# A change to a kernel

A Trainium2 kernel in raw Bass. Each change is traced through the code before it is run; then its result is given, and at the end why.

## The inputs

From the reference program:

~~~python
D_MODEL = 1024
BATCH = 1
SEQ = 256
DEPTH = 2
DEC_BATCH = 8
DEC_SEQ = 4
PAST_LEN = 2048
PAGE_SIZE = 128
D_MIX = D_MODEL
D_A = D_MIX // 4
D_B = D_MIX // 4
D_C = D_MIX // 4
D_D = D_MIX - D_A - D_B - D_C
CONV_A_W = 31
CONV_C_W = 3
CHUNK = 128
N_HEADS_B = 4
HD_B = D_B // N_HEADS_B
POOL_WINDOWS = (2, 4, 8, 16)
N_POOL_GROUPS = 4
POOL_GC = D_D // N_POOL_GROUPS
POOL_PAST = 15
D_IN = 2 * D_A + 2 * D_B + 3 * D_C + D_D
SPLIT_POINTS = (D_A, 2 * D_A, 2 * D_A + D_B, 2 * D_A + 2 * D_B, 2 * D_A + 2 * D_B + D_C,
                2 * D_A + 2 * D_B + 2 * D_C, 2 * D_A + 2 * D_B + 3 * D_C)
D_FF = (7 * D_MODEL) // 2
N_EXPERTS = 8
TOP_K = 2
MOE_BLOCK = 128
N_DENSE = (DEPTH + 1) // 2
N_MOE = DEPTH // 2
ALPHA = (2.0 * DEPTH) ** 0.25
BETA = (8.0 * DEPTH) ** -0.25
LN_EPS = 1e-5
kernel_name = "hymba_conv_gmlp_pool_deepnorm_decode"
~~~

The reference program's inputs, by name, type and shape:

~~~text
x_prompt: float32 [1, 256, 1024]
x_sample: float32 [8, 4, 1024]
state_conv_a: float32 [2, 8, 30, 256]
state_conv_c: float32 [2, 8, 2, 256]
state_pool_d: float32 [2, 8, 15, 256]
ln_in_g: float32 [1024]
ln_in_b: float32 [1024]
w_in: float32 [2, 1024, 2048]
conv_a_w: float32 [2, 31, 256]
conv_a_b: float32 [2, 256]
ln_a_g: float32 [2, 256]
ln_a_b: float32 [2, 256]
ln_v_g: float32 [2, 256]
ln_v_b: float32 [2, 256]
w_s: float32 [2, 4, 128, 128]
b_s: float32 [2, 4, 128]
conv_c_w: float32 [2, 3, 256]
w_pool: float32 [2, 4, 64, 64]
pool_scale: float32 [2, 256]
w_out: float32 [2, 1024, 1024]
ln_mix_g: float32 [2, 1024]
ln_mix_b: float32 [2, 1024]
w_ff_gate: float32 [1, 1024, 3584]
w_ff_up: float32 [1, 1024, 3584]
w_ff_down: float32 [1, 3584, 1024]
w_router: float32 [1, 1024, 8]
w_e_gate: float32 [1, 8, 1024, 3584]
w_e_up: float32 [1, 8, 1024, 3584]
w_e_down: float32 [1, 8, 3584, 1024]
ln_ffn_g: float32 [2, 1024]
ln_ffn_b: float32 [2, 1024]
~~~

## The kernel

This version passes the check below. Parts that the changes do not touch are left out, as marked.

~~~python
from contextlib import ExitStack
import numpy as np
import concourse.bass as bass
from concourse import mybir
ALU = mybir.AluOpType
ACT = mybir.ActivationFunctionType
AX_X = mybir.AxisListType.X
F32 = mybir.dt.float32
F32R = mybir.dt.float32r
I32 = mybir.dt.int32
U32 = mybir.dt.uint32
P = 128
DEPTH, D_MODEL, SEQ, DEC_BATCH, DEC_SEQ = 2, 1024, 256, 8, 4
N_SAMPLE = DEC_BATCH * DEC_SEQ
TOKENS = SEQ + N_SAMPLE
KB = D_MODEL // P
# ... lines 17 to 22 left out
D_FF, N_EXPERTS = 3584, 8
# ... lines 24 to 26 left out
TT = 3
# ... lines 28 to 31 left out
SPLIT = 3
FPC = 2
CH = KB * FPC * P
GROUPS = FB // FPC
# ... lines 36 to 41 left out
W = 128
# ... lines 43 to 45 left out
N_ITEMS = N_EXPERTS + MAX_EXTRA + 1
PAIRS = N_EXPERTS // 2
# ... lines 48 to 59 left out
Z_BLOCKS = [2, 3, 0, 1, 6, 7, 4, 5, 14, 15, 12, 13, 8, 9, 10, 11]
# ... lines 61 to 71 left out
    at = 2 * KB + layer * VEC_LAYER
# ... lines 73 to 78 left out
    at = 0
# ... lines 80 to 84 left out
def build(nc, t_in, t_out):
    ctx = ExitStack()
    with ctx:
        def sb(name, shape, dt=F32):
            return ctx.enter_context(nc.sbuf_tensor(name, shape, dt))
        def sem(name):
            return ctx.enter_context(nc.semaphore(name))
# ... lines 92 to 113 left out
        ones = sb("ones", [P, P])
# ... lines 115 to 132 left out
        rstd_tok = sb("rstd_tok", [P, TT])
# ... lines 134 to 139 left out
        bank = [ctx.enter_context(nc.psum_tensor(f"bank{i}", [P, 512], F32)) for i in range(8)]
# ... lines 141 to 148 left out
        at = 0
        acc_a_w, at = part(work, at, MB, TC)
        sig_w, at = part(work, at, MB, TC)
        gv_w, at = part(work, at, MB, TC)
        gu_w, at = part(work, at, MB, TC)
        cc_w, at = part(work, at, MB, TC)
        acc_a, sig, gv, gu, cc = (v[:, :, 0:TOKENS] for v in (acc_a_w, sig_w, gv_w, gu_w, cc_w))
        vn, at = part(work, at, MB, TOKENS)
        sq_s, at = part(work, at, MB, TOKENS)
        acc_c, at = part(work, at, MB, LEN_C)
        sum_a, at = part(work, at, MB, LEN_D)
        sum_b, at = part(work, at, MB, LEN_D)
        v_tok, at = part(work, at, TT, MB * P)
        acc_p, at = part(work, at, MB, SEQ)
        last_prod, at = part(work, at, SEQ)
# ... lines 164 to 187 left out
        at = 0
        gate_e, at = part(work, at, 2, GC)
# ... lines 190 to 196 left out
        h_tok_hi = over_work("h_tok_hi", [P, TT, D_MODEL])
        h_tok_lo = over_work("h_tok_lo", [P, TT, D_MODEL])
        sel = over_work("sel", [P, TT, 2 * W])
        at = 0
# ... lines 201 to 209 left out
        tok_rows = [x_rows[:, 0, :], x_rows[:, 1, :], r_tok[:, 2, :]]
# ... lines 211 to 214 left out
        a_lo = [v[:, 0:GB * W].rearrange("p (f n) -> p f n", f=GB) for v in (ad_lo, odd_lo)]
# ... lines 216 to 219 left out
        at = OWN_AT
        slot_gate, at = part(ybuf, at, 2)
        item_pos, at = part(ybuf, at, TT, N_ITEMS)
        item_gate, at = part(ybuf, at, TT, N_ITEMS)
        logit, at = part(ybuf, at, TT, N_EXPERTS)
        logit_t, at = part(ybuf, at, TOKENS)
        key, at = part(ybuf, at, TT, N_EXPERTS)
        hot, at = part(ybuf, at, 2, TT, N_EXPERTS)
        hot1, hot2 = hot[:, 0, :, :], hot[:, 1, :, :]
        row_stats, at = part(ybuf, at, TT, 12)
        row_mean_var, at = part(ybuf, at, TT, 2)
        less_mean_rstd, at = part(ybuf, at, TT)
        logit_bias, at = part(ybuf, at, TT, N_EXPERTS)
        top_value, at = part(ybuf, at, TT, 8)
        top_index, at = part(ybuf, at, TT, 8)
        top_index = top_index.bitcast(U32)
        top_no, at = part(ybuf, at, TT, 2)
        chosen, at = part(ybuf, at, TT, N_EXPERTS)
        cand_pos, at = part(ybuf, at, TT, CAND)
        cand_gate, at = part(ybuf, at, TT, CAND)
        col, at = part(ybuf, at, 8, TT)
        row_sum, at = part(ybuf, at, 2 * TT)
        less_mean, at = part(ybuf, at, TT)
        sq_sum, at = part(ybuf, at, TT)
        halves, at = part(ybuf, at, TT, 2)
        carrier, at = part(ybuf, at, 3 * TT)
        counts, at = part(ybuf, at, N_EXPERTS)
        is_extra, at = part(ybuf, at, CAND)
        extra_rank, at = part(ybuf, at, CAND)
        picked, at = part(ybuf, at, MAX_EXTRA, CAND)
        tmp, at = part(ybuf, at, max(MAX_EXTRA, CAND) * CAND)
        tab_f, at = part(ybuf, at, 1 + MAX_EXTRA)
        assert at <= KB * TOKENS
        def const(name, dims=None):
            a, n = cst_at(name)
            v = cst[:, a:a + n]
            return v.rearrange("p (a b) -> p a b", a=dims) if dims else v
        ident = const("ident")
        before = const("before")
# ... lines 259 to 284 left out
        st_a, st_c, st_d, st_v, st_y = sem("st_a"), sem("st_c"), sem("st_d"), sem("st_v"), sem("st_y")
        router_set, bias_logits, counts_ready = sem("router_set"), sem("bias_logits"), sem("counts_ready")
        logits_ready, logits_out, logits_turned = sem("logits_ready"), sem("logits_out"), sem("logits_turned")
        r_turned, tok_stats, mix_var, mix_rstd = sem("r_turned"), sem("tok_stats"), sem("mix_var"), sem("mix_rstd")
        mean_rstd_ready, tok_full, x_full = sem("mean_rstd_ready"), sem("tok_full"), sem("x_full")
# ... lines 290 to 295 stand in the diff
        y_rows_free = sem("y_rows_free")
        mix_rows_in = [sem(f"mix_rows_in{t}") for t in range(TT)]
        rows_mixed, y_turned, y_even, y_odd = sem("rows_mixed"), sem("y_turned"), sem("y_even"), sem("y_odd")
        less_mean_done, tok_sq, tok_var = sem("less_mean_done"), sem("tok_sq"), sem("tok_var")
        tok_rstd, tok_normed = sem("tok_rstd"), sem("tok_normed")
        slot_row_ready, x_rows_in = sem("slot_row_ready"), sem("x_rows_in")
        route, exp_done, chosen_ready, pos_ready = (sem("route"), sem("exp_done"),
                                                    sem("chosen_ready"), sem("pos_ready"))
# ... lines 304 to 309 left out
        sel_ready, sel_w_ready, gathered = sem("sel_ready"), sem("sel_w_ready"), sem("gathered")
# ... lines 311 to 326 left out
        for layer in range(DEPTH):
            for j, c in enumerate(Z_CHUNKS):
                stream.append((t_in["w_in"][layer, 0, c], z_ready, 16 * layer + FPC * (j + 1)))
            for j, c in enumerate(OUT_CHUNKS):
                whole.append(len(stream))
                done = (w_out_done, 3 * layer + j + 1) if j < 3 else (proj_ready, KB * (proj_uses + 1))
                stream.append((t_in["w_out"][layer, c, 0], *done))
            proj_uses += 1
            if layer == 0:
# ... lines 336 to 338 left out
                for g in range(GROUPS):
                    done = (down_chunk, FPC * (g + 1)) if g < GROUPS - 1 else (proj_ready, 8 * proj_uses + 8)
                    stream.append((t_in["w_ff_down"][0, g, 0], *done))
# ... lines 342 to 371 left out
        MIX_AT = [13, 15, 18, 21, 29, 31]
        SELECT_AT = [11, 12]
        def in_cuts(stage):
            return KB * ["in", "mix0", "ffn0"].index(stage)
# ... lines 376 to 383 stand in the diff
            xt = t_in["x_t"].rearrange("(k p) t -> p k t", p=P)
            for half in range(2):
                sp.dma_start(h[:, 4 * half:4 * half + 4, :], xt[:, 4 * half:4 * half + 4, :]).then_inc(x_in[half], 16)
            sp.dma_start(vec[:, :], t_in["vec"]).then_inc(vec_in, 16)
# ... lines 388 to 426 left out
        def _(pe):
            mm = nc.tensor.matmul
            def keep_warm(b, n):
                for _ in range(n):
                    mm(bank[b][:, 384:512], ones[:, :], ones[:, :], start=True, stop=True)
            def ln_sums(name, x, sq, ready):
                n, nb = LNS.index(name), LN_BLOCKS[name]
                summed = name in SUMMED
                if summed:
                    use = SUMMED.index(name)
                    if name == "ffn0":
                        pe.wait_ge(r_ready, KB + 1)
                        keep_warm(6, 6)
                    pe.wait_ge(r_summed, (KB - 1) * (use + 1))
                    mm(bank[MEAN_BANK[name]][:, 0:TOKENS], ones[:, :], r_sums[use], start=True, stop=False)
                left = D_ORDER[7] if name[:3] == "mix" else KB - 1
                for b in [left] if summed else range(KB // 2) if name == "in" else range(nb):
                    ready(b)
                    last = mm(bank[MEAN_BANK[name]][:, 0:TOKENS], ones[:, :], x[:, b, :],
                              start=(b == 0 and not summed), stop=(b == nb - 1 or summed))
                if name == "in":
                    pe.wait_ge(x_summed, KB // 2 - 1)
                    last = mm(bank[MEAN_BANK[name]][:, 0:TOKENS], ones[:, :], sq[:, 0, :], start=False, stop=True)
                last.then_inc(ln_mean, 1)
                if name in ("in", "mix0", "ffn0"):
                    keep_warm(4, 12 if name == "in" else 8)
# ... lines 453 to 471 left out
            def w_parts(out, c, at, hi, lo, first, last):
                slot = cut_no(c) % SPLIT
# ... lines 474 to 477 left out
            def z_first_chunk(c0, i, norm=None):
                c = c0 + i
                slot = cut_no(c) % SPLIT
# ... lines 481 to 483 left out
                for turn, (w, x) in enumerate(order):
# ... lines 485 to 490 left out
                    for k in range(KB):
# ... lines 492 to 495 left out
                        for n in range(FPC * i, FPC * (i + 1)):
                            at = k * FPC * P + Z_BLOCKS[n] % FPC * P
                            last = mm(bank[n][:, 0:TC], w_slots[w][:, at:at + P], x_parts[x][:, k, 0:TC],
                                      start=(turn == 0 and k == 0), stop=(turn == 2 and k == KB - 1),
                                      skip_group_check=True)
# ... lines 501 to 522 left out
            def z_block(layer, n, c0):
                if layer == 0 and n == 4:
                    c = c0 + n // FPC
                    slot, at = cut_no(c) % SPLIT, Z_BLOCKS[n] % FPC * P
# ... lines 527 to 542 left out
            def mixer(layer, c0, norm):
# ... lines 544 to 592 left out
                def project(d, j):
                    c = c1 + j
                    for kk in range(FPC):
                        k = Y_ORDER[j * FPC + kk]
                        at = kk * D_MODEL + d * P
                        last = mm(bank[(6 + d) % 8][:, 0:TOKENS], ring[c % SLOTS][:, at:at + P], y[:, k, :],
                                  start=(j == 0 and kk == 0), stop=(j == KB // FPC - 1 and kk == FPC - 1),
                                  skip_group_check=True)
# ... lines 601 to 639 left out
            def dense(c0, norm):
# ... lines 641 to 653 left out
                for g in range(1, GROUPS):
                    for which, ready in ((0, gate_ready), (1, up_ready)):
                        c = c0 + 2 * g + which
                        pe.wait_ge(lo_done, cut_no(c) + 1)
                        for f in range(FPC * g, FPC * (g + 1)):
# ... lines 659 to 664 left out
                            last.then_inc(ready, 1)
# ... lines 666 to 687 left out
            keep_warm(7, 8)
# ... lines 689 to 695 left out
            def turn_rows(half):
                pe.wait_ge(r_ready, 2 * KB + (5 if half else KB))
                for t in range(TT):
                    rows = TILE_ROWS[t]
                    for j in range(4):
                        last = nc.tensor.transpose(bank[TURN_BANKS[half][t]][0:rows, j * P:(j + 1) * P],
# ... lines 702 to 705 left out
            for k in range(KB):
                last = mm(bank[1][0:N_EXPERTS, 0:TOKENS], router_g[:, k, :], r[:, k, :], start=(k == 0), stop=(k == KB - 1))
            last.then_inc(logits_ready, 1)
            pe.wait_ge(router_set, 5)
            keep_warm(7, 3)
# ... lines 711 to 715 left out
            last.then_inc(logits_turned, 1)
            keep_warm(1, 8)
            pe.wait_ge(chosen_ready, 1)
            all_chosen = chosen.rearrange("p t e -> p (t e)")
            mm(bank[7][:, 0:24], before[:, :], all_chosen[:, 0:24], start=True, stop=False, skip_group_check=True)
# ... lines 721 to 744 stand in the diff
                        last = mm(bank[7][:, 300 + 2 * e:302 + 2 * e], sel[:, t, e * W:(e + 1) * W],
                                  row_num[:, t, :], start=(t == 0), stop=(t == TT - 1))
                last.then_inc(row_sums, 1)
            def turn_pair(p, q):
                pe.wait_ge(x_rows_in, 32 * p)
                for k in range(2 * q, 2 * q + 2):
                    for e in range(2):
                        at = k % 2 * 2 * W + e * W
# ... lines 753 to 759 stand in the diff
                            last = mm(bank[4 + k // 4][:, k % 4 * W:(k % 4 + 1) * W],
                                      rows[:, t, k * P:(k + 1) * P], sel[:, t, 0:W],
                                      start=(t == 0 and rows is h_tok_hi), stop=(t == TT - 1 and rows is h_tok_lo))
                    if k % 4 == 3:
                        last.then_inc(gathered, 1)
            def parts(out, hi, lo, w_at, columns, first, last):
                slot = (CUT0 + w_at) % SPLIT
                for n, (x, w) in enumerate(((hi, w_hi), (hi, w_lo), (lo, w_hi))):
# ... lines 768 to 779 stand in the diff
            pe.sem_inc(scattered, (N_EXPERTS - 1) * PARTS)
            for s in (sel_w_ready, sel_turned, scat_ready):
                pe.sem_inc(s, TABLED)
            for s in (y_hi_done, y_lo_done):
                pe.sem_inc(s, 2 * TABLED)
            def item(i, e, x_from, after, x_next=None, tabled=False):
# ... lines 786 to 798 left out
                def turn(g):
                    pe.wait_ge(e_act, i * E_GROUPS + g + 1)
                    for f in range(GB):
                        last = nc.tensor.transpose(bank[6][:, f * W:(f + 1) * W], gate_e[:, g % 2, f * P:(f + 1) * P],
# ... lines 803 to 852 left out
                for q in range(2):
                    for n, (t, half) in enumerate(SCATTERED):
# ... lines 855 to 859 left out
                        last = mm(out, to, y_lo[q][:, 4 * half:4 * half + 4, :], start=False, stop=(q == 1),
                                  skip_group_check=True)
# ... lines 862 to 882 left out
        def _(act):
            A = nc.scalar.activation
            def v_at(name, layer, b):
                a = vec_at(name, layer) + b
                return vec[:, a:a + 1]
            def ln_squares(name, x, sq):
                for b in range(LN_BLOCKS[name]):
                    act.wait_ge(ln_xc, LN_AT[name] + b + 1)
                    A(sq[:, b, :], x[:, b, :], ACT.Square).then_inc(ln_sq, 1)
            def ln_gain(name, x, out, g, bias, func=ACT.Identity):
                for b in range(LN_BLOCKS[name]):
                    act.wait_ge(ln_xn, OUT_AT[name] + b + 1)
                    A(out[:, b, :], x[:, b, :], func, scale=vec[:, g + b:g + b + 1],
                      bias=vec[:, bias + b:bias + b + 1]).then_inc(ln_out, 1)
            def z_out(layer, n, func, *outs):
                act.wait_ge(z_scaled, 16 * layer + n + 1)
                z, bias = z_to[n][:, 0:TOKENS], z_to[n][:, TOKENS:TOKENS + 1]
# ... lines 900 to 905 left out
            def cut(c):
# ... lines 907 to 914 left out
                A(w_hi[n % SPLIT][:, :], ring[c % SLOTS][:, :], ACT.Copy).then_inc(hi_done, 1)
            def bias_parts(bias):
                A(x_hi[:, :, TOKENS:TOKENS + 1], vec[:, bias:bias + KB].unsqueeze(2), ACT.Copy).then_inc(bias_hi, 1)
            def scaled_hi(name, x, g, first=0, last=KB):
                for b in range(first, last):
                    act.wait_ge(ln_xc, LN_AT[name] + b + 1)
                    A(x_hi[:, b, 0:TOKENS], x[:, b, :], ACT.Copy, scale=vec[:, g + b:g + b + 1]).then_inc(in_hi_done, 1)
            def finish(name, g, bias):
                for b in range(KB):
                    act.wait_ge(h_scaled, KB * DEFERRED.index(name) + b + 1)
                    A(h[:, b, :], h[:, b, :], ACT.Identity, scale=vec[:, g + b:g + b + 1],
                      bias=vec[:, bias + b:bias + b + 1]).then_inc(h_done, 1)
            def mixer(layer, c0):
                def first_taps_a():
                    act.wait_ge(z_dve, 6 * layer + 2)
                    for b in range(MB):
                        A(acc_a[:, b, 0:SEQ], ext_a[:, b, 0:SEQ], ACT.Identity, scale=v_at("conv_a_w", layer, b),
                          bias=v_at("conv_a_b", layer, b)).then_inc(first_tap_a, 1)
                def first_taps_c():
                    n_out = LEN_C - PAST_C
                    for b in range(MB):
                        act.wait_ge(z_dve, 6 * layer + 3 + b)
                        A(acc_c[:, b, 0:n_out], ext_c[:, b, 0:n_out], ACT.Copy,
                          scale=v_at("conv_c_w", layer, b)).then_inc(first_tap_c, 1)
# ... lines 939 to 950 left out
                def side_prods(n):
                    tap = DVE_TAPS + n
                    for b in range(MB):
# ... lines 954 to 959 left out
                        A(to, ext_a[:, b, tap:tap + SEQ], ACT.Copy, scale=v_at("conv_a_w", layer, tap * MB + b)).then_inc(side_prod, 1)
# ... lines 961 to 982 left out
                z_out(layer, 11, ACT.Identity, cc[:, 1, :])
                ln_gain(f"v{layer}", gv, vn, vec_at("ln_v_g", layer), vec_at("ln_v_b", layer))
                for b in range(MB):
                    act.wait_ge(mapped_d, 2 * layer + b + 1)
                    A(y[:, 6 + b, :], bank[4 + b][:, 0:TOKENS], ACT.Copy,
                      scale=v_at("pool_scale", layer, b)).then_inc(y_d, 1)
                act.wait_ge(v_turned, 2 * layer + 1)
                A(v_tok[:, 0:2, :], bank[6][:, :].rearrange("p (t n) -> p t n", t=2), ACT.Copy).then_inc(v_tok_act, 1)
                act.wait_ge(v_turned, 2 * layer + 2)
                A(v_tok[0:N_SAMPLE, 2, :], bank[7][0:N_SAMPLE, 0:MB * P], ACT.Copy).then_inc(v_tok_act, 1)
# ... lines 993 to 1023 left out
            def hidden_hi(f):
# ... lines 1025 to 1027 left out
                A(ad_hi[:, f % 2 * TOKENS:(f % 2 + 1) * TOKENS], act_d[:, f, :], ACT.Copy).then_inc(act_hi_done, 1)
            mixer(0, 0)
            scaled_hi("mix0", r, vec_at("ln_mix_g", 0))
            ln_squares("mix0", r, sq_l)
            for g in range(GROUPS):
                for f in range(FPC * g, FPC * (g + 1)):
                    act.wait_ge(gate_scaled, f + 1)
                    A(gate_d[:, f % 2, :], gate_d[:, f % 2, :], ACT.Silu,
                      bias=gate_w[:, f % 2, TOKENS:TOKENS + 1]).then_inc(silu_done, 1)
                cut(DENSE_AT + 2 * g + 3)
                cut(DENSE_AT + 2 * g + 4)
                if g == 1:
                    finish("mix0", vec_at("ln_mix_g", 0), vec_at("ln_mix_b", 0))
# ... lines 1041 to 1052 left out
            scaled_hi("ffn0", r, vec_at("ln_ffn_g", 0))
            ln_squares("ffn0", r, sq_l)
            cut(DOWN_AT + GROUPS + 2)
            mixer(1, DOWN_AT + GROUPS)
            act.wait_ge(st_v, 128)
# ... lines 1058 to 1070 stand in the diff
                    act.wait_ge(x_lo_done, q - 1)
# ... lines 1072 to 1078 stand in the diff
                act.wait_ge(gathered, 4 * p + q + 1)
                A(xs_hi[:, :, 2 * q:2 * q + 2, :], bank[2 + q % 2][:, :].rearrange("p (k e n) -> p e k n", k=2, e=2),
                  ACT.Copy).then_inc(x_hi_done, 1)
            def tokens_full(n, half):
                act.wait_ge(gathered, 4 * PAIRS + 2 * (n - N_EXPERTS) + half + 1)
                for k in range(4):
# ... lines 1085 to 1092 stand in the diff
                act.wait_ge(chunk_done, i * CPI + SPLIT + CPI)
                act.wait_ge(y_rows_free, i + 1)
                for half in range(2):
                    A(y_rows[i % 2][:, 512 * half:512 * half + 512], bank[4 + half][:, :], ACT.Copy).then_inc(y_out, 1)
            def item(i, e, after, x_next=None, n_items=None, tabled=False, held=False):
                for p in range(CPI + 1):
                    for kind, g in before_split(p):
                        if kind == "silu":
# ... lines 1101 to 1103 left out
                            A(gate_e[:, g % 2, :], bank[2 * (g % 2)][:, :], ACT.Silu).then_inc(e_silu, 1)
                        if kind == "parts":
                            act.wait_ge(a_turned, i * E_GROUPS + g + 1)
                            A(a_hi[g % 2], bank[6][:, :].rearrange("p (f n) -> p f n", f=GB),
                              ACT.Copy).then_inc(a_hi_done, 1)
                    if CUT_AHEAD <= p < CPI:
                        item_arrived(act, i, p)
                        act.wait_ge(chunk_done, i * CPI + p + 1)
                        A(w_hi[(CUT0 + p) % SPLIT][:, :], ring[(START + p) % SLOTS][:, :], ACT.Copy).then_inc(hi_done, 1)
# ... lines 1113 to 1117 left out
                def cut_next():
                    for p in range(CUT_AHEAD):
                        item_arrived(act, i + 1, p)
                        act.wait_ge(chunk_done, i * CPI + CPI + p + 1)
                        A(w_hi[(CUT0 + p) % SPLIT][:, :], ring[(START + p) % SLOTS][:, :], ACT.Copy).then_inc(hi_done, 1)
                if n_items is None:
# ... lines 1124 to 1132 left out
                for half in range(2):
                    A(y_hi[e][:, 4 * half:4 * half + 4, :], bank[4 + half][:, :].rearrange("p (k n) -> p k n", k=4),
                      ACT.Copy, scale=slot_gate[:, e:e + 1]).then_inc(y_hi_done, 1)
                if n_items is not None:
# ... lines 1137 to 1140 left out
            for j in range(PAIRS - 1):
# ... lines 1142 to 1148 left out
            for t in range(TT):
                rows = TILE_ROWS[t]
                act.wait_ge(less_mean_done, n_items * TT + t + 1)
                A(ring[t][0:rows, 0:D_MODEL], r_tok[0:rows, t, :], ACT.Square, bias=less_mean[0:rows, t:t + 1],
                  accum_out=sq_sum[0:rows, t:t + 1]).then_inc(tok_sq, 1)
            for b in range(0, KB, 2):
                act.wait_ge(y_turned, b + 1)
                A(h[:, b, :], bank[b][:, 0:TOKENS], ACT.Identity, scale=v_at("ln_ffn_g", 1, b),
                  bias=v_at("ln_ffn_b", 1, b)).then_inc(y_even, 1)
        @block.vector
        def _(dve):
            V = nc.vector
            def v_at(name, layer, b):
                a = vec_at(name, layer) + b
                return vec[:, a:a + 1]
# ... lines 1164 to 1238 left out
            def mixer(layer, c0):
# ... lines 1240 to 1243 left out
                for b in range(MB):
                    n = 2 + b
                    z, bias = z_to[n][:, 0:TOKENS], z_to[n][:, TOKENS:TOKENS + 1]
# ... lines 1247 to 1254 left out
                def gated():
# ... lines 1256 to 1258 left out
                    for b in range(MB):
                        n = 12 + b
                        z, bias = z_to[n][:, 0:TOKENS], z_to[n][:, TOKENS:TOKENS + 1]
# ... lines 1262 to 1321 left out
                def gate_c():
                    for b in range(MB):
                        n = 14 + b
                        z, bias = z_to[n][:, 0:TOKENS], z_to[n][:, TOKENS:TOKENS + 1]
# ... lines 1326 to 1403 left out
            V.memset(ones[:, :], 1.0).then_inc(ones_ready, 1)
# ... lines 1405 to 1498 left out
            for half in (1, 0):
                for t in range(TT):
                    rows = TILE_ROWS[t]
                    dve.wait_ge(r_turned, (0 if half else TT) + t + 1)
                    V.bn_stats(out=row_stats[0:rows, t, 6 * half:6 * half + 6],
                               in_=bank[TURN_BANKS[half][t]][0:rows, :]).then_inc(tok_stats, 1)
# ... lines 1505 to 1511 left out
            def step(ins):
                steps[0] += 1
                ins.then_inc(route, 1)
                dve.wait_ge(route, steps[0])
            def over_experts(v):
                return v.unsqueeze(2).broadcast_to([P, TT, N_EXPERTS])
            rank8 = const("rank8").unsqueeze(1).broadcast_to([P, TT, N_EXPERTS])
            def row_part(n):
# ... lines 1520 to 1535 stand in the diff
            V.scalar_tensor_tensor(out=less_mean_rstd[:, :], in0=row_mean_var[:, :, 0], scalar=-1.0, in1=rstd_tok[:, :],
                                   op0=ALU.mult, op1=ALU.mult).then_inc(mean_rstd_ready, 1)
            dve.wait_ge(mean_rstd_ready, 1)
            dve.wait_ge(router_set, 5)
            for t in range(TT):
                last = V.scalar_tensor_tensor(out=logit_bias[:, t, :], in0=router_b[:, 1, :], scalar=less_mean_rstd[:, t:t + 1],
                                              in1=router_b[:, 0, :], op0=ALU.mult, op1=ALU.add)
# ... lines 1543 to 1549 stand in the diff
                last = V.scalar_tensor_tensor(out=logit[0:rows, t, :], in0=bank[7][0:rows, at:at + N_EXPERTS],
                                              scalar=rstd_tok[0:rows, t:t + 1], in1=logit_bias[0:rows, t, :],
                                              op0=ALU.mult, op1=ALU.add)
            step(last)
            for t in range(TT):
                last = V.max(out=top_value[:, t, :], in_=logit[:, t, :])
            step(last)
            for t in range(TT):
                last = V.max_index(out=top_index[:, t, :], in_max=top_value[:, t, :], in_values=logit[:, t, :])
            step(last)
            step(V.tensor_copy(top_no[:, :, :], top_index[:, :, 0:2]))
            step(V.tensor_tensor(hot[:, :, :, :],
                                 const("expert_no", TT).unsqueeze(1).broadcast_to([P, 2, TT, N_EXPERTS]),
                                 top_no.rearrange("p t c -> p c t").unsqueeze(3).broadcast_to([P, 2, TT, N_EXPERTS]),
# ... lines 1564 to 1570 stand in the diff
            step(V.scalar_tensor_tensor(out=item_p, in0=bank[7][:, 0:24].rearrange("p (t e) -> p t e", t=TT),
                                        scalar=1.0, in1=chosen[:, :, :], op0=ALU.add, op1=ALU.mult))
            step(V.tensor_scalar(item_p, item_p, -1.0, None, ALU.add))
            def select(*columns):
                for e, column in enumerate(columns):
                    for t in range(TT):
                        rows = TILE_ROWS[t]
                        last = V.tensor_scalar(sel[0:rows, t, e * W:(e + 1) * W], const("slot")[0:rows, :],
                                               item_pos[0:rows, t, column], None, ALU.is_equal)
                last.then_inc(sel_ready, 1)
            def select_half(p, e):
                column = 2 * p + e
                for t in range(TT):
                    rows = TILE_ROWS[t]
                    last = V.tensor_scalar(sel[0:rows, t, e * W:(e + 1) * W], const("slot")[0:rows, :],
# ... lines 1586 to 1596 stand in the diff
                    rows = TILE_ROWS[t]
                    V.tensor_tensor(r_tok[0:rows, t, :], tok_rows[t][0:rows, :], y_rows[0][0:rows, :],
                                    ALU.mult).then_inc(rows_scaled, 1)
                def shift_rows(t):
                    rows = TILE_ROWS[t]
# ... lines 1602 to 1608 left out
                dve.wait_ge(exp_done, 1)
                step(V.tensor_scalar(col[:, 3, :], col[:, 2, :], 1.0, None, ALU.add))
                yield
                step(V.reciprocal(col[:, 4, :], col[:, 3, :]))
                yield
                step(V.tensor_tensor(col[:, 5, :], col[:, 4, :], col[:, 2, :], ALU.mult))
                yield
                step(V.tensor_tensor(item_g, hot1, over_experts(col[:, 4, :]), ALU.mult))
                yield
                step(V.tensor_tensor(hot2, hot2, over_experts(col[:, 5, :]), ALU.mult))
# ... lines 1619 to 1627 stand in the diff
                    yield
                    scale_rows(t)
                    yield
                    yield
                    yield
# ... lines 1633 to 1636 left out
                for m in range(LEVELS):
                    a = m * N_EXPERTS
                    V.tensor_scalar(is_extra[:, a:a + N_EXPERTS], counts[:, :], float((m + 1) * W), None, ALU.is_gt)
                    V.tensor_scalar(cand_pos[:, :, a:a + N_EXPERTS], item_p, -float((m + 1) * W), None, ALU.add)
                    step(V.tensor_copy(cand_gate[:, :, a:a + N_EXPERTS], item_g))
                    yield
                square = tmp[:, 0:CAND * CAND].rearrange("p (a b) -> p a b", a=CAND)
                step(V.tensor_tensor(square, const("earlier", CAND),
                                     is_extra[:, :].unsqueeze(1).broadcast_to([P, CAND, CAND]), ALU.mult))
                yield
                step(V.tensor_reduce(extra_rank[:, :], square, AX_X, ALU.add))
                yield
                step(V.tensor_tensor(picked[:, :, :], extra_rank[:, :].unsqueeze(1).broadcast_to([P, MAX_EXTRA, CAND]),
                                     const("extra_no").unsqueeze(2).broadcast_to([P, MAX_EXTRA, CAND]), ALU.is_equal))
                yield
                step(V.tensor_tensor(picked[:, :, :], picked[:, :, :],
                                     is_extra[:, :].unsqueeze(1).broadcast_to([P, MAX_EXTRA, CAND]), ALU.mult))
                yield
                for src, dst in ((cand_pos, item_pos), (cand_gate, item_gate)):
                    for t in range(TT):
                        prod = tmp[:, 0:MAX_EXTRA * CAND].rearrange("p (a b) -> p a b", a=MAX_EXTRA)
                        step(V.tensor_tensor(prod, picked[:, :, :],
                                             src[:, t, :].unsqueeze(1).broadcast_to([P, MAX_EXTRA, CAND]), ALU.mult))
                        yield
                        step(V.tensor_reduce(dst[:, t, N_EXPERTS:N_EXPERTS + MAX_EXTRA], prod, AX_X, ALU.add))
                        yield
                    step(V.memset(dst[:, :, N_ITEMS - 1:N_ITEMS], 0.0))
                    yield
                prod = tmp[:, 0:MAX_EXTRA * CAND].rearrange("p (a b) -> p a b", a=MAX_EXTRA)
                step(V.tensor_tensor(prod, picked[:, :, :],
                                     const("cand_expert").unsqueeze(1).broadcast_to([P, MAX_EXTRA, CAND]), ALU.mult))
                yield
                step(V.tensor_reduce(tab_f[:, 1:1 + MAX_EXTRA], prod, AX_X, ALU.add))
                yield
                step(V.tensor_reduce(tab_f[:, 0:1], is_extra[:, :], AX_X, ALU.add))
                yield
                step(V.tensor_scalar(tab_f[:, 0:1], tab_f[:, 0:1], float(N_EXPERTS), None, ALU.add))
# ... lines 1674 to 1676 left out
                step(V.tensor_scalar(key[:, :, :], rank8, float(N_EXPERTS - TABLED), None, ALU.is_gt))
                yield
                step(V.scalar_tensor_tensor(out=logit[:, :, :], in0=item_p, scalar=float(W), in1=key[:, :, :],
                                            op0=ALU.is_lt, op1=ALU.mult))
                yield
                step(V.tensor_scalar(key[:, :, :], rank8, -float(W), float(TT * P + W * N_EXPERTS - TOKENS),
                                     ALU.mult, ALU.add))
                yield
                step(V.tensor_tensor(key[:, :, :], key[:, :, :], item_p, ALU.add))
                yield
                step(V.tensor_tensor(key[:, :, :], key[:, :, :], logit[:, :, :], ALU.mult))
                yield
                for which, at in ((hot1, 6), (chosen[:, :, :], 7)):
                    step(V.tensor_tensor(logit[:, :, :], key[:, :, :], which, ALU.mult))
                    yield
                    step(V.tensor_reduce(col[:, at, :], logit[:, :, :], AX_X, ALU.add))
                    yield
                step(V.tensor_tensor(col[:, 7, :], col[:, 7, :], col[:, 6, :], ALU.subtract))
                yield
                V.tensor_scalar(token_row[:, :, :], col[:, 6:8, :], float(TOKENS), None, ALU.add).then_inc(token_row_ready, 1)
# ... lines 1697 to 1705 left out
            def tokens_parts(n, half):
                dve.wait_ge(x_full, 4 + 2 * (n - N_EXPERTS) + half + 1)
                full = gate_e[:, half, :].rearrange("p (k n) -> p k n", k=4)
                V.tensor_copy(xs_hi[:, 1, 4 * half:4 * half + 4, :], full).then_inc(x_hi_done, 1)
                dve.wait_ge(x_hi_done, 4 * PAIRS + 2 * (n - N_EXPERTS) + half + 1)
                V.tensor_tensor(xs_lo[:, 1, 4 * half:4 * half + 4, :], full,
                                xs_hi[:, 1, 4 * half:4 * half + 4, :].bitcast(F32), ALU.subtract).then_inc(x_lo_done, 1)
            for q in range(4):
                dve.wait_ge(x_full, q + 1)
                full = gate_e[:, q % 2, :].rearrange("p (k e n) -> p e k n", k=2, e=2)
                V.tensor_copy(xs_hi[:, :, 2 * q:2 * q + 2, :], full).then_inc(x_hi_done, 1)
# ... lines 1717 to 1735 left out
                        last = V.tensor_scalar(sel_w[0:rows, t, :], const("slot")[0:rows, :],
                                               item_pos[0:rows, t, bass.ds(i, 1)], item_gate[0:rows, t, bass.ds(i, 1)],
                                               ALU.is_equal, ALU.mult)
# ... lines 1739 to 1815 left out
            V.tensor_copy(row_num[:, :, :], const("row_no").unsqueeze(2).broadcast_to([P, TT, 2])).then_inc(row_num_set, 1)
# ... lines 1817 to 1832 left out
            def norm_rows(t):
                rows = TILE_ROWS[t]
                dve.wait_ge(tok_rstd, t + 1)
                V.tensor_scalar(r_tok[0:rows, t, :], r_tok[0:rows, t, :], less_mean[0:rows, t:t + 1],
                                rstd_tok[0:rows, t:t + 1], ALU.add, ALU.mult).then_inc(tok_normed, 1)
# ... lines 1838 to 1848 left out
        def _(pool):
            G = nc.gpsimd
            def layer_norm_root(name):
                n = LNS.index(name)
                pool.wait_ge(ln_ve, n + 1)
                G.tensor_tensor(rstd_tok[:, :], var_tok[:, :], minus_half[:, :], ALU.pow).then_inc(ln_rs, 1)
            G.memset(w_pool[:, :, :, :], 0.0).then_inc(pool_set, 1)
            pool.wait_ge(pool_set, 1)
            def load_past(layer):
                for ext, past, src, done in ((ext_a, PAST_A, "past_a", past_a), (ext_c, PAST_C, "past_c", past_c),
                                             (ext_d, POOL_PAST, "past_d", past_d)):
                    for b in range(MB):
                        v = samples_of(ext, b, past, 0, past)
                        s = t_in[src][layer, b * P:(b + 1) * P]
                        for half in range(2):
                            lo = 4 * half
                            G.dma_start(v[:, lo:lo + 4, :], s[:, lo:lo + 4, :]).then_inc(done, 16)
# ... lines 1866 to 1885 left out
            def store_rows(layer, ext, past, name, done):
                for b in range(MB):
                    G.dma_start(t_out[name + "_p"][layer, b * P:(b + 1) * P], ext[:, b, SEQ:SEQ + past]).then_inc(done, 16)
                    G.dma_start(t_out[name + "_s"][layer, b * P:(b + 1) * P],
                                samples_of(ext, b, past, DEC_SEQ, DEC_SEQ + past)).then_inc(done, 16)
            for layer in range(DEPTH):
# ... lines 1892 to 1919 left out
                if layer + 1 == DEPTH:
# ... lines 1921 to 1925 left out
                    for v in (h_tok_hi, h_tok_lo):
                        G.memset(v[:, 2, :].bitcast(F32), 0.0).then_inc(pad_ready, 1)
                    pool.wait_ge(mix_var, 1)
                    G.tensor_tensor(rstd_tok[:, :], var_tok[:, :], minus_half[:, :], ALU.pow).then_inc(mix_rstd, 1)
                    pool.wait_ge(pad_ready, 2)
                    pool.wait_ge(gb_in, 32)
                    pool.wait_ge(pad_ready, 2)
                    G.dma_start(token_rows[TOKENS:TT * P, :], h_tok_hi[TILE_ROWS[2]:P, 2, :].bitcast(F32)).then_inc(rows_out, 16)
# ... lines 1934 to 1939 left out
                    def fetch(out, at, done, n=TT * P):
                        G.indirect_dma_start(out=out, out_offset=None, in_=token_rows[0:n, :],
                                             in_offset=bass.IndirectOffsetOnAxis(at, 0)).then_inc(done, 16)
                    for i in range(TABLED):
# ... lines 1944 to 1950 left out
                        G.dma_start(token_rows[at:at + W, :], y_rows[i % 2][:, :]).then_inc(y_rows_out, 16)
# ... lines 1952 to 1954 left out
                    pool.wait_ge(gathered, 4 * PAIRS)
# ... lines 1956 to 1976 left out
def blocks(w, rows, cols):
# ... lines 1978 to 1982 left out
def constants():
# ... lines 1984 to 1989 left out
    c["slot"] = np.tile(np.arange(W), (P, 1))
# ... lines 1991 to 1995 left out
    c["earlier"] = np.tile(np.tril(np.ones((CAND, CAND)), -1).reshape(-1), (P, 1))
# ... lines 1997 to 1999 left out
def kernel(**inputs):
# ... lines 2001 to 2004 left out
    rows = np.concatenate([x["x_prompt"].reshape(SEQ, D_MODEL), x["x_sample"].reshape(N_SAMPLE, D_MODEL)])
# ... lines 2006 to 2015 left out
    bias = np.concatenate([x["b_s"], x["b_s"], np.tile(x["b_s"][:, :, :DEC_SEQ], (1, 1, DEC_BATCH))], axis=2)
# ... lines 2017 to 2042 left out
~~~

## The check

Each version is built for the chip and then run in the instruction-level simulator with its race detector on. The run must end, and the outputs must be finite and agree with the reference within bounds. A version can fail by a data race, a semaphore race, a deadlock, NaN or inf, wrong values, a read of memory that it has not written, or a refusal by the build. The simulator fills memory that was never written with NaN and refuses most reads of bytes that still belong to an earlier tile.

## Change 1, to the kernel above

~~~diff
--- before.py
+++ after.py
@@ -290,6 +290,7 @@
         gb_in, rows_scaled, top_diff = sem("gb_in"), sem("rows_scaled"), sem("top_diff")
         h_tok_hi_done, h_tok_lo_done = sem("h_tok_hi_done"), sem("h_tok_lo_done")
         pad_ready, r_start = sem("pad_ready"), sem("r_start")
+        counts_out = sem("counts_out")
         rows_staged, rows_out, row_sums = sem("rows_staged"), sem("rows_out"), sem("row_sums")
         row_num_set = sem("row_num_set")
         y_out, y_rows_out, token_row_ready = sem("y_out"), sem("y_rows_out"), sem("token_row_ready")
@@ -376,8 +377,9 @@
         D_ORDER = [0, 6, 7, 4, 5, 2, 3, 1]
         DEFERRED_BIAS = [vec_at("ln_in_b"), vec_at("ln_mix_b", 0), vec_at("ln_ffn_b", 0)]
         MEAN_BANK = {n: 7 if n[0] == "a" else 6 for n in LNS}
-        TURNS = [(0, 0), (0, 1), (1, 0), (1, 1), (2, 0), (2, 1)]
+        TURNS = [(t, half) for half in range(2) for t in range(TT)]
         TURN_BANKS = [[2, 3, 0], [6, 4, 5]]
+        FIRST_BANKS = [0, 7, 2, 3, 6, 4, 5, 1]
         block = ctx.enter_context(nc.Block())
         @block.sync
         def _(sp):
@@ -721,24 +723,32 @@
             mm(bank[7][:, 8:24], ones[:, :], all_chosen[:, 0:16], start=False, stop=False, skip_group_check=True)
             mm(bank[7][:, 16:24], ones[:, :], all_chosen[:, 0:8], start=False, stop=True,
                skip_group_check=True).then_inc(pos_ready, 1)
-            keep_warm(1, 7)
+            for s in range(TT):
+                last = mm(bank[1][:, 320:328], ones[:, :], chosen[:, s, :], start=(s == 0), stop=(s == TT - 1))
+            last.then_inc(counts_ready, 1)
             def first_bank(k):
-                return bank[min(k, 6)][:, k // 7 * 2 * W:(k // 7 + 1) * 2 * W]
+                return bank[FIRST_BANKS[k]][:, 0:2 * W]
             def gather_first():
-                pe.wait_ge(sel_ready, 1)
                 pe.wait_ge(pad_ready, 2)
-                for blocks in (range(KB - 1), [KB - 1]):
-                    for rows, ready in ((h_tok_hi, h_tok_hi_done), (h_tok_lo, h_tok_lo_done)):
+                for half in range(2):
+                    for t in range(TT):
+                        pe.wait_ge(h_tok_hi_done, TT * (half + 1))
+                        if half == 0:
+                            pe.wait_ge(sel_ready, t + 1)
+                        for k in range(4 * half, 4 * half + 4):
+                            if k == KB - 1 and t == 0:
+                                pe.wait_ge(counts_out, 1)
+                            mm(first_bank(k), h_tok_hi[:, t, k * P:(k + 1) * P], sel[:, t, :], start=(t == 0), stop=False,
+                               skip_group_check=True)
+                    for k in range(4 * half, 4 * half + 4):
                         for t in range(TT):
-                            pe.wait_ge(ready, 2 * t + 2)
-                            for k in blocks:
-                                last = mm(first_bank(k), rows[:, t, k * P:(k + 1) * P], sel[:, t, :],
-                                          start=(t == 0 and rows is h_tok_hi), stop=(t == TT - 1 and rows is h_tok_lo),
-                                          skip_group_check=True)
-                                if t == TT - 1 and rows is h_tok_lo and k % 2:
-                                    last.then_inc(gathered, 1)
+                            pe.wait_ge(h_tok_lo_done, TT * half + t + 1)
+                            last = mm(first_bank(k), h_tok_lo[:, t, k * P:(k + 1) * P], sel[:, t, :], start=False,
+                                      stop=(t == TT - 1), skip_group_check=True)
+                        if k % 2:
+                            last.then_inc(gathered, 1)
             def number_rows(p):
-                pe.wait_ge(sel_ready, p + 1)
+                pe.wait_ge(sel_ready, TT + p)
                 pe.wait_ge(row_num_set, 1)
                 for e in range(2):
                     for t in range(TT):
@@ -753,7 +763,7 @@
                         last = nc.tensor.transpose(bank[2 + q % 2][:, at:at + W], x_rows[:, e, k * P:(k + 1) * P], ident)
                 last.then_inc(gathered, 1)
             def gather_one(n):
-                pe.wait_ge(sel_ready, PAIRS + n - N_EXPERTS + 1)
+                pe.wait_ge(sel_ready, TT + PAIRS + n - N_EXPERTS)
                 for k in range(KB):
                     for t in range(TT):
                         for rows in (h_tok_hi, h_tok_lo):
@@ -768,12 +778,7 @@
                     ins = mm(out, x, w[slot][:, columns], start=(first and n == 0), stop=(last and n == 2),
                              skip_group_check=True)
                 return ins
-            pe.wait_ge(tok_full, 6)
             gather_first()
-            keep_warm(7, 3)
-            for s in range(TT):
-                last = mm(bank[7][:, 320:328], ones[:, :], chosen[:, s, :], start=(s == 0), stop=(s == TT - 1))
-            last.then_inc(counts_ready, 1)
             pe.sem_inc(chunk_done, SPLIT)
             pe.sem_inc(added, N_EXPERTS * PARTS)
             pe.sem_inc(less_mean_done, N_EXPERTS * TT)
@@ -1058,13 +1063,13 @@
             act.wait_ge(mean_rstd_ready, 1)
             for n, (t, half) in enumerate(TURNS):
                 rows = TILE_ROWS[t]
-                if n == 4:
+                if n == 2:
                     act.wait_ge(logits_ready, 1)
-                A(tok_rows[t][0:rows, half * 512:(half + 1) * 512], bank[TURN_BANKS[half][t]][0:rows, :], ACT.Identity,
-                  scale=rstd_tok[0:rows, t:t + 1],
-                  bias=less_mean_rstd[0:rows, t:t + 1]).then_inc(tok_full, 1)
-            act.wait_ge(top_diff, 1)
-            A(col[:, 2, :], col[:, 2, :], ACT.Exp).then_inc(exp_done, 1)
+                    act.wait_ge(pad_ready, 2)
+                for out, done in ((tok_rows[t][0:rows, half * 512:(half + 1) * 512], tok_full),
+                                  (h_tok_hi[0:rows, t, half * 512:(half + 1) * 512], h_tok_hi_done)):
+                    A(out, bank[TURN_BANKS[half][t]][0:rows, :], ACT.Identity, scale=rstd_tok[0:rows, t:t + 1],
+                      bias=less_mean_rstd[0:rows, t:t + 1]).then_inc(done, 1)
             def first_full(q):
                 act.wait_ge(gathered, q + 1)
                 if q >= 2:
@@ -1072,7 +1077,7 @@
                 for k in range(2):
                     c = 2 * q + k
                     last = A(gate_e[:, q % 2, k * 2 * W:(k + 1) * 2 * W],
-                             bank[min(c, 6)][:, c // 7 * 2 * W:(c // 7 + 1) * 2 * W], ACT.Identity, scale=v_at("ln_mix_g", 1, 2 * q + k),
+                             bank[FIRST_BANKS[c]][:, 0:2 * W], ACT.Identity, scale=v_at("ln_mix_g", 1, 2 * q + k),
                              bias=v_at("ln_mix_b", 1, 2 * q + k))
                 last.then_inc(x_full, 1)
             def pair_hi(p, q):
@@ -1085,8 +1090,12 @@
                     last = A(gate_e[:, half, k * W:(k + 1) * W], bank[4 + half][:, k * W:(k + 1) * W], ACT.Identity,
                              scale=v_at("ln_mix_g", 1, 4 * half + k), bias=v_at("ln_mix_b", 1, 4 * half + k))
                 last.then_inc(x_full, 1)
-            for q in range(4):
-                first_full(q)
+            first_full(0)
+            first_full(1)
+            act.wait_ge(top_diff, 1)
+            A(col[:, 2, :], col[:, 2, :], ACT.Exp).then_inc(exp_done, 1)
+            first_full(2)
+            first_full(3)
             for s in (st_a, st_c, st_d):
                 act.wait_ge(s, 64 * DEPTH)
             def table_result(i):
@@ -1520,16 +1529,10 @@
                 t, half = TURNS[n]
                 rows, columns = slice(0, TILE_ROWS[t]), slice(half * 512, (half + 1) * 512)
                 return tok_rows[t][rows, columns], (rows, t, columns)
-            def tokens_high(*turns):
+            def tokens_low(*turns):
                 for n in turns:
                     full, at = row_part(n)
                     dve.wait_ge(tok_full, n + 1)
-                    if n == 4:
-                        dve.wait_ge(pad_ready, 2)
-                    V.tensor_copy(h_tok_hi[at], full).then_inc(h_tok_hi_done, 1)
-            def tokens_low(*turns):
-                for n in turns:
-                    full, at = row_part(n)
                     dve.wait_ge(h_tok_hi_done, n + 1)
                     V.tensor_tensor(h_tok_lo[at], full, h_tok_hi[at].bitcast(F32), ALU.subtract).then_inc(h_tok_lo_done, 1)
             dve.wait_ge(mix_rstd, 1)
@@ -1543,7 +1546,6 @@
             step(last)
             dve.wait_ge(logits_ready, 1)
             V.tensor_copy(logit_t[0:N_EXPERTS, :], bank[1][0:N_EXPERTS, 0:TOKENS]).then_inc(logits_out, 1)
-            tokens_high(0)
             dve.wait_ge(logits_turned, 1)
             for t in range(TT):
                 rows, at = TILE_ROWS[t], 64 + t * N_EXPERTS
@@ -1564,7 +1566,7 @@
                                  ALU.is_equal))
             V.tensor_tensor(chosen[:, :, :], hot1, hot2, ALU.add).then_inc(chosen_ready, 1)
             V.tensor_tensor(col[:, 2, :], top_value[:, :, 1], top_value[:, :, 0], ALU.subtract).then_inc(top_diff, 1)
-            tokens_high(1, 2)
+            tokens_low(0)
             dve.wait_ge(pos_ready, 1)
             dve.wait_ge(chosen_ready, 1)
             item_p = item_pos[:, :, 0:N_EXPERTS]
@@ -1586,11 +1588,14 @@
                                            item_pos[0:rows, t, column:column + 1], None, ALU.is_equal)
                 if e:
                     last.then_inc(sel_ready, 1)
-            V.tensor_tensor(sel[:, :, :].rearrange("p t (e n) -> p t e n", e=2),
-                            const("slot").unsqueeze(1).unsqueeze(1).broadcast_to([P, TT, 2, W]),
-                            item_pos[:, :, 0:2].unsqueeze(3).broadcast_to([P, TT, 2, W]), ALU.is_equal).then_inc(sel_ready, 1)
-            tokens_high(3, 4, 5)
-            tokens_low(*range(6))
+            for t in range(TT):
+                V.tensor_tensor(sel[:, t, :].rearrange("p (e n) -> p e n", e=2),
+                                const("slot").unsqueeze(1).broadcast_to([P, 2, W]),
+                                item_pos[:, t, 0:2].unsqueeze(2).broadcast_to([P, 2, W]), ALU.is_equal).then_inc(sel_ready, 1)
+            tokens_low(1, 2)
+            dve.wait_ge(counts_ready, 1)
+            V.tensor_copy(counts[:, :], bank[1][:, 320:328]).then_inc(counts_out, 1)
+            tokens_low(3, 4, 5)
             item_g = item_gate[:, :, 0:N_EXPERTS]
             def extra_items():
                 def scale_rows(t):
@@ -1619,9 +1624,7 @@
                 yield
                 step(V.tensor_tensor(item_g, item_g, hot2, ALU.add))
                 yield
-                dve.wait_ge(counts_ready, 1)
-                step(V.tensor_copy(counts[:, :], bank[7][:, 320:328]))
-                yield
+                dve.wait_ge(counts_out, 1)
                 dve.wait_ge(gb_in, 32)
                 for t in range(TT):
                     yield
~~~

### Trace

1. Hunks in order.
   - Semaphore `counts_out` is added.
   - `TURNS` becomes half-major; `FIRST_BANKS = [0, 7, 2, 3, 6, 4, 5, 1]` is added.
   - PE: the counts matmuls move to `bank[1][:, 320:328]` right after `pos_ready`. `keep_warm(1, 7)` and `keep_warm(7, 3)` go. `gather_first` is rebuilt in two halves, and `number_rows` and `gather_one` get new `sel_ready` thresholds. `pe.wait_ge(tok_full, 6)` goes.
   - ACT: it now writes both `tok_rows` and `h_tok_hi` from PSUM, with its gate at n == 2. `first_full` reads the new banks. Exp moves between `first_full(1)` and `first_full(2)`.
   - DVE: `tokens_high` goes and `tokens_low` is spread out. The `sel` build is split per t, with three increments. The counts copy increments `counts_out`.

2. `TURNS` run by hand: n=0 (0,0), n=1 (1,0), n=2 (2,0), n=3 (0,1), n=4 (1,1), n=5 (2,1). The banks are 2, 3, 0, 6, 4, 5. The first t=2 trip used to be n=4 and is now n=2. The gate `if n == 2` with `logits_ready` and `pad_ready` 2 therefore still precedes the first write of `r_tok[:, 2, :]` and of `h_tok_hi[0:32, 2]`. Pool zeroes all of `h_tok_hi[:, 2, :]` before it increments `pad_ready`, so the zeros cannot land over data.

3. Is the new ACT write to `h_tok_hi` legal? It is an Identity from PSUM fp32 into an SBUF tile that is read elsewhere with `.bitcast(F32)`. ACT already writes split parts of this kind, for example `A(x_hi[...], ..., ACT.Copy, ...)`. Scale and bias are [rows,1] pointers, in the same form as the old `tok_full` write. `tokens_low` subtracts the stored high part from the full value, so hi + lo still rebuilds the value.

4. Does that write come too early for the work memory beneath it? The old high copy came after DVE's `logits_ready`; turns 0 and 1 now come only after `mean_rstd_ready`. That semaphore follows `mix_rstd`, the `bn_stats` over `r_turned`, and hence the finished `r`. The mixer's work data has been consumed into `r` by then. The remaining reader is the outgoing store of v, and `act.wait_ge(st_v, 128)` stands just above on ACT's own queue. The logits matmul reads `r` and `router_g`. The placement of `router_g` is left out, and no printed line puts it in the work area.

5. DVE `tokens_low(n)` waits `tok_full` ≥ n+1 and `h_tok_hi_done` ≥ n+1. ACT increments both once per turn in the same order, so the index n names the same tile. For n=2 the `h_tok_lo` rows follow `pad_ready` through ACT's wait. Lo order is n = 0, then 1, 2, then 3, 4, 5. PE waits `TT * half + t + 1`: 1, 2, 3, then 4, 5, 6, and these match turns (t, half).

6. PE half 0: `h_tok_hi_done` ≥ 3 means ACT has read banks 2, 3 and 0 twice. Blocks 0..3 go to banks 0, 7, 2, 3. Bank 7 was last read by DVE for `logit` and for `bank[7][:, 0:24]`. Both reads precede the `sel` build through `step`, and `pe.wait_ge(sel_ready, 1)` closes it. Half 1 waits for 6 before banks 6, 4 and 5. Of the gather's writes, ACT's reads of 6, 4, 5 for turns 3..5 can overlap only those to 0, 7, 2, 3, which are different banks. The PSUM collision rule in the Trainium skill concerns two engines in one bank and quadrant, so nothing collides.

7. Bank 1: the logits at columns 0:288 are copied by DVE before `logits_out`. PE's lines that turn the logits need that copy, but their wait is left out; `chosen_ready` in any case follows the copy on DVE and gates the counts. Counts start with `start=True` in bank 1, and DVE copies columns 320:328 and increments `counts_out`. PE waits `counts_out` at k == 7, t == 0, before its first write to bank 1. No other accumulation is open there.

8. Accumulation groups: each of the four banks of a half holds one group. The hi matmul at t=0 starts, hi t=1,2 and lo t=0,1,2 add, and lo t=2 stops. The per-bank clearing by the first matmul touches only its own group. `gathered` rises at k = 1, 3, 5, 7, to 4 in all, as `first_full(q)` expects with q+1. Block pairs for q are banks (0,7), (2,3), (6,4), (5,1), written and read by the same list.

9. `sel_ready` totals: the first build gives 3 instead of 1. The pair p ≥ 1 threshold was p+1 and is now 3+p. `gather_one(8)` needed 5 and now needs 7 = 3 + 3 + 1. Both agree. The `sel` slices of t are waited for in half 0; half 1 inherits that by queue order.

10. Cycle search.
    - PE half 0 needs lo 1..3. DVE's `tokens_low(0)` needs only ACT turn 0, and `tokens_low(1, 2)` follows `pos_ready`, which PE gives before the gather.
    - DVE waits `counts_ready`, also given before the gather; half 1 then needs `counts_out` and lo 4..6, whose waits are ACT turns 3..5.
    - ACT after turn 5 needs `gathered` 1 and 2, which need only lo ≤ 3. `first_full(0)` and `(1)` use both `gate_e` slots with no wait on DVE.
    - Exp needs `top_diff`, issued long before. DVE's `exp_done` wait comes after all `tokens_low`.
    - `first_full(2)` needs `x_lo_done`, which DVE gives from slots already filled. No circle forms.

11. Does `counts` stay correct? `extra_items` waits `counts_out` on DVE itself before reading. `chosen` is not rewritten in the printed lines. The value is the same three-tile sum of ones times `chosen`.

12. Bank reuse after the gather. `number_rows` writes `bank[7][:, 300:...]`, and bank 7 is now read by `first_full(0)`. Its wait is `TT + p` with p ≥ 1, so DVE must have rebuilt `sel`, which cannot happen before the gather has read it. Where that select stands against `x_full` is left out, though `SELECT_AT` places selection inside an item, which needs x.

13. Item 0 may write bank 1 (probably the up product) while `first_full(3)` still reads block 7 there. A chunk is `KB * FPC * P` columns, and an item's gate product runs over all eight k. The gate product would then need every `x_lo_done`, and so `x_full` 4, before an up product begins. The item's own lines are left out; nothing printed contradicts this.

14. Earlier `first_full(0)` overlaps `tokens_low(3, 4, 5)`. `gate_e` and `h_tok_hi` both live through the later `gather_one` and items, and `tok_rows` lie in `x_rows` and `r_tok`, which are also live beside `gate_e`. No overlap follows from the printed lines.

15. Weighing: all recounted thresholds agree, every reused bank has a wait, and no cycle appears. The riskiest new access is block 7 in bank 1 beside the counts, closed by `pe.wait_ge(counts_out, 1)`. The residual risk is a bank race on 7 or 1 against item 0 in the unprinted lines. The forecast is a pass.

Verdict before the run: it passes the check (chance of passing: 82 in 100).

### Result

The version passed the check. It also gave the right result on a Trainium2 chip.

## Why change 1 passed

A near version failed with a data race:

~~~text
PsumBankConflict: PSUM bank conflict (core 0): DVE READ(bank7) and the earlier PE WRITE(bank7) both use PSUM bank 7, partitions 0-31, and nothing orders them: the earlier instruction is PE instruction #3099 and engine DVE is only synchronized with PE instructions through #3096.
Prior Instruction I-4080 :  PE Matmult out=[dt.float32@bank7_set+320:[[512, 128], [1, 8]]] in=[dt.float32@ybuf_set+1115:[[2304, 128], [1, 8]], dt.float32@ones_set:[[128, 128], [1, 128]]] start_tensor_calc=False stop_tensor_calc=True tile_size=(128, 128) tile_position=(0, 0)  update:S[counts_ready]++1
[cut]
~~~

From that version to this one:

~~~diff
--- before.py
+++ after.py
@@ -380,5 +380,5 @@
         TURNS = [(t, half) for half in range(2) for t in range(TT)]
         TURN_BANKS = [[2, 3, 0], [6, 4, 5]]
-        FIRST_BANKS = [0, 1, 2, 3, 6, 4, 5, 7]
+        FIRST_BANKS = [0, 7, 2, 3, 6, 4, 5, 1]
         block = ctx.enter_context(nc.Block())
         @block.sync
@@ -725,5 +725,5 @@
                skip_group_check=True).then_inc(pos_ready, 1)
             for s in range(TT):
-                last = mm(bank[7][:, 320:328], ones[:, :], chosen[:, s, :], start=(s == 0), stop=(s == TT - 1))
+                last = mm(bank[1][:, 320:328], ones[:, :], chosen[:, s, :], start=(s == 0), stop=(s == TT - 1))
             last.then_inc(counts_ready, 1)
             def first_bank(k):
@@ -1595,5 +1595,5 @@
             tokens_low(1, 2)
             dve.wait_ge(counts_ready, 1)
-            V.tensor_copy(counts[:, :], bank[7][:, 320:328]).then_inc(counts_out, 1)
+            V.tensor_copy(counts[:, :], bank[1][:, 320:328]).then_inc(counts_out, 1)
             tokens_low(3, 4, 5)
             item_g = item_gate[:, :, 0:N_EXPERTS]
~~~

The easiest break was the place where the counts matmuls land. They now follow `pos_ready` at once, so DVE can still be reading the positions with `in0=bank[7][:, 0:24]` while PE goes on. In the near version the counts went to `bank[7][:, 320:328]`. The message shows a DVE read of bank 7 and the PE matmul that updates `counts_ready`, with DVE synchronized with PE only through #3096 while the matmul is #3099. The three counts matmuls end at #3099, so #3096 is the matmul that updates `pos_ready`; between its waits on `pos_ready` and `counts_ready`, DVE's only read of bank 7 is the `bank[7][:, 0:24]` one.

Different columns do not help. The Trainium skill's PSUM page says that two engines in one bank and quadrant collide even at disjoint columns.

Here the counts go to `bank[1][:, 320:328]`. DVE's only printed read of bank 1 before that is the `logit_t` copy, which precedes `chosen_ready` on DVE, and PE waits `chosen_ready`. Bank 7 is next written by gather block 1, behind `pe.wait_ge(sel_ready, t + 1)`; the `sel` build follows the bank 7 read through `step`. Block 7 enters bank 1 only after `pe.wait_ge(counts_out, 1)`.

Before the change, the counts also used bank 7, but came after `gather_first()`, whose `sel_ready` wait protected them.

The trace in hindsight. The forecast was right. Steps 6 and 7 decided it: bank 7 is closed by `sel_ready`, bank 1 by `chosen_ready` and `counts_out`. They did not say that the bank choice for the counts was itself the danger, since `pos_ready` does not order DVE's bank 7 read before the next PE matmuls. Steps 12 and 13 rested on left-out lines about selection and item 0, and step 4 on the unprinted place of `router_g`; the pass found no race there in the simulator, and the chip run gave right results.

To carry over. When matmuls are moved earlier on the PE queue, check for each PSUM bank they write that the other engine's last read of that bank, at any column, is ordered before them by a wait that PE has already met.
